# A change to a kernel

A Trainium2 kernel in Tile. Each change is traced through the code before it is run; then its result is given, and at the end why.

## The inputs

From the reference program:

~~~python
D_MODEL = 1024
BATCH = 1
SEQ = 512
DEPTH = 2
GRID_W = 64
ROPE_THETA = 10000.0
EPS = 1e-6
Q_BLOCK = 128
MLA_HEADS = 8
MLA_Q_LORA = 256
MLA_KV_LORA = 128
MLA_NOPE = 64
MLA_ROPE = 32
MLA_V = 64
MLA_QK = MLA_NOPE + MLA_ROPE
GQA_HEADS = 8
GQA_KV_HEADS = 2
GQA_HEAD_DIM = 64
POOL_WINDOWS = (2, 4, 8, 16)
POOL_GROUPS = 4
POOL_GROUP = 128
POOL_WIDTH = POOL_GROUPS * POOL_GROUP
N_BRANCH = 3
MLA_OUT = MLA_HEADS * MLA_V
GQA_OUT = GQA_HEADS * GQA_HEAD_DIM
D_FF = 2816
CONV_W = 3
IN_SIZES = (MLA_Q_LORA, MLA_KV_LORA, MLA_ROPE,
            GQA_HEADS * GQA_HEAD_DIM, GQA_KV_HEADS * GQA_HEAD_DIM, GQA_KV_HEADS * GQA_HEAD_DIM,
            POOL_WIDTH, N_BRANCH * D_MODEL)
IN_WIDTH = (MLA_Q_LORA + MLA_KV_LORA + MLA_ROPE
            + (GQA_HEADS + 2 * GQA_KV_HEADS) * GQA_HEAD_DIM
            + POOL_WIDTH + N_BRANCH * D_MODEL)
kernel_name = 'hybrid_mla_gqa_pool_convffn_encoder'
_drawn_inputs = setup_inputs
def setup_inputs(seed: int = 0) -> dict:
    key = jax.random.key(seed)
    ks = jax.random.split(key, 24)
    f32 = jnp.float32
    def dense(k, shape, fan_in):
        return jax.random.normal(k, shape, f32) * (fan_in ** -0.5)
    def gain(k, shape):
        return 1.0 + 0.1 * jax.random.normal(k, shape, f32)
    L = DEPTH
    conv_center = jnp.zeros((CONV_W, 1), f32).at[CONV_W // 2].set(1.0)
    return {
        'x': jax.random.normal(ks[0], (BATCH, SEQ, D_MODEL), f32),
        'attn_norm_g': gain(ks[1], (L, D_MODEL)),
        'w_in': dense(ks[2], (L, D_MODEL, IN_WIDTH), D_MODEL),
        'mla_q_norm_g': gain(ks[3], (L, MLA_Q_LORA)),
        'mla_w_uq': dense(ks[4], (L, MLA_Q_LORA, MLA_HEADS * MLA_QK), MLA_Q_LORA),
        'mla_kv_norm_g': gain(ks[5], (L, MLA_KV_LORA)),
        'mla_w_ukv': dense(ks[6], (L, MLA_KV_LORA, MLA_HEADS * (MLA_NOPE + MLA_V)), MLA_KV_LORA),
        'mla_q_head_g': gain(ks[7], (L, MLA_QK)),
        'mla_k_head_g': gain(ks[8], (L, MLA_QK)),
        'gqa_q_head_g': gain(ks[9], (L, GQA_HEAD_DIM)),
        'gqa_k_head_g': gain(ks[10], (L, GQA_HEAD_DIM)),
        'pool_w': dense(ks[11], (L, POOL_GROUPS, POOL_GROUP, POOL_GROUP), POOL_GROUP),
        'pool_scale': gain(ks[12], (L, POOL_WIDTH)),
        'w_branch_mla': dense(ks[13], (L, MLA_OUT, D_MODEL), MLA_OUT),
        'w_branch_gqa': dense(ks[14], (L, GQA_OUT, D_MODEL), GQA_OUT),
        'w_branch_pool': dense(ks[15], (L, POOL_WIDTH, D_MODEL), POOL_WIDTH),
        'w_out': dense(ks[16], (L, D_MODEL, D_MODEL), D_MODEL),
        'ffn_norm_g': gain(ks[17], (L, D_MODEL)),
        'ffn_w_up': dense(ks[18], (L, D_MODEL, 2 * D_FF), D_MODEL),
        'ffn_conv_w': conv_center[None] + 0.3 * jax.random.normal(ks[19], (L, CONV_W, 2 * D_FF), f32),
        'ffn_conv_b': 0.01 * jax.random.normal(ks[20], (L, 2 * D_FF), f32),
        'ffn_w_down': dense(ks[21], (L, D_FF, D_MODEL), D_FF),
    }
def setup_inputs(seed=0):
    import zlib
    import numpy as np
    out = dict(_drawn_inputs(seed))
    spreads = {}
    factors = {'mla_q_norm_g': 7.654,
     'mla_kv_norm_g': 4.207,
     'mla_q_head_g': 6.963,
     'mla_k_head_g': 6.554,
     'gqa_q_head_g': 8.0,
     'gqa_k_head_g': 8.0,
     'ffn_conv_b': 5.543}
    for name, (base, spread) in spreads.items():
        noise = np.random.default_rng([zlib.crc32(name.encode()), seed]).standard_normal(out[name].shape)
        drawn = base * np.exp(spread * noise) if base else spread * noise
        out[name] = __import__('jax').numpy.asarray(drawn.astype(out[name].dtype))
    for name, factor in factors.items():
        out[name] = (out[name] * factor).astype(out[name].dtype)
    return out
~~~

## The kernel

This version passes the check below. Parts that the changes do not touch are left out, as marked.

~~~python
import heapq
from contextlib import ExitStack
import numpy as np
import concourse.bass as bass
import concourse.tile as tile
from concourse import mybir
from concourse._compat import with_exitstack
F32 = mybir.dt.float32
F32R = mybir.dt.float32r
I32 = mybir.dt.int32
AF = mybir.ActivationFunctionType
ALU = mybir.AluOpType
AX = mybir.AxisListType
PSUM = bass.MemoryType.PSUM
P = 128
T = 512
D = 1024
KC = D // P
L = 2
EPS = 1e-6
GRID_W = 64
D_FF = 2816
FC = D_FF // P
WINDOWS = (2, 4, 8, 16)
SLOT = 512
NSLOT = 47
WIDE = 528
NWIDE = 5
RAW = 3
ALONE = 8
EXTRA = (("q", 2, (2, 5)), ("n", 2, (6, 7)), ("v", 1, (1, 3)))
SOONER = {1: 3 * KC, 0: 6 * KC}
LAG = {2: 1, 1: 4, 0: 8}
PRO = 0.47
MID = 5
PRE_A = 16
PRE_B = 8
LA, LAP, LAF = 3, 4, 6
# ... lines 39 to 45 stand in the diff
RSQRT_BITS = 1597463007.0
SLACK = 35
PLAN = {"gqa": (-4.2, -1.0, -0.2, 0.0, 0.65, 2.411, 4.57, 32.003),
        "mla": (-6.2, -2.9, -1.0, 0.1, 0.64, 1.678, 1.82, 35.5)}
D_ROW, D_OUT, D_IN, D_LAT = 3.4, 3.2, 4.0, 6.0
D_SUM = 2.0
D_ISSUE, D_ADD = 0.9, 4.5
REST = 0.4
W_BIAS = 2.54
C_BIAS = 0.2
PRM_AG, PRM_FG, PRM_PS, PRM_CQ, PRM_CKV = 0, 8, 16, 20, 22
PRM_W0 = 23
PRM_W1 = PRM_W0 + 2 * FC
PRM_W2 = PRM_W1 + 2 * FC
PRM_B = PRM_W2 + 2 * FC
PRM_MQ = PRM_B + 2 * FC
NPRM = PRM_MQ + 2
C_ID, C_CG, C_SG, C_CM, C_SM, C_EDGE, C_GRP, C_SEL = 0, 128, 384, 640, 768, 896, 960, 1088
NCST = C_SEL + 16
def _order(br):
    r, lag = [], LAG[br]
    for m in range(KC + lag):
        r += [(k, pos.index(m)) for k, b, pos in EXTRA if b == br and m in pos]
        if m < KC:
            r.append(("g", m))
        if m >= lag:
            r.append(("b", m - lag))
    return r
WIDTHS = {"g": [T, T], "b": [T], "q": [384, 384], "n": [256], "v": [256]}
UNITS = {"g": KC, "b": 4, "q": 4, "n": 2, "v": 2}
def _widths():
    r = [384] * KC + [T] * 8 + [T] * KC + [288] * MID + [T] + [288] * (KC - MID)
    for br in (2, 1, 0):
        late = []
        for k, _ in _order(br):
            if k in "nv":
                late = WIDTHS[k]
            else:
                r += WIDTHS[k][:1] + late + WIDTHS[k][1:]
                late = []
    return r + [T] * (2 * KC)
def _groups():
    e = np.cumsum(SIZES)
    return [(int(b - n), int(b)) for n, b in zip(SIZES, e)]
def _ffn():
    toks, late = [], []
    for g, (c0, c1) in enumerate(_groups()):
        dealt = len(late) - (KEEP * SIZES[g - 1] if g == len(SIZES) - 1 else 0)
        for n, c in enumerate(range(c0, c1)):
            if g == 0:
                toks += [("u", c, 0), ("u", c, 1)]
                continue
            now = late[:dealt * (n + 1) // (c1 - c0) - dealt * n // (c1 - c0)]
            late = late[len(now):]
            for f in FORMS:
                toks.append(("f", c, f))
                if f in SPOTS:
                    k = SPOTS.index(f)
                    toks += now[len(now) * k // len(SPOTS):len(now) * (k + 1) // len(SPOTS)]
        late += [("d", g, m, i) for m in range(KC) for i in range(c1 - c0)]
    return toks + late
def _layer_units():
# ... lines 108 to 114 stand in the diff
            r.append(("u" if tok[1] < len(SIZES) - 1 else "p", T))
# ... lines 116 to 126 stand in the diff
            units.append((u[1], first))
            continue
        if len(slots) <= KC or alone[-1] or slots[-1] + u[0] > 1024:
            slots.append(0)
            alone.append(False)
        pieces.append((len(slots) - 1, slots[-1], u[0]))
        slots[-1] += u[0]
        units.append((kind, len(pieces) - 1))
    return pieces, slots, units, alone
class Filler:
    def __init__(self, gen, total):
        self.gen, self.total, self.done = gen, total, 0
    def step(self):
        if self.done < self.total:
            next(self.gen)
            self.done += 1
            return True
        return False
    def upto(self, target):
        while self.done < min(self.total, round(target)):
            self.step()
    def finish(self):
        self.upto(self.total)
        for _ in self.gen:
            raise AssertionError("more units than said")
class Clock:
    SEM = 0.15
    def __init__(self):
        self.now, self.n, self.heap, self.busy = 0.0, 0, [], False
        self.fin, self.free, self.ready = 0.0, {}, {}
        self.source = self.last = None
    def at(self, dt, fn):
        heapq.heappush(self.heap, (self.now + dt, self.n, fn))
        self.n += 1
    def took(self, engine, cost):
        start = self.now + (0.0 if self.source is None else 0.13 if self.source == engine else self.SEM)
        self.free[engine] = max(start, self.free.get(engine, 0.0)) + cost
        self.last = engine
        self.fin = max(self.fin, self.free[engine])
    def pop(self):
        t, _, fn = heapq.heappop(self.heap)
        keep, self.now = self.now, t
        busy, self.busy = self.busy, True
        self.fin = t
        fn()
        self.busy = busy
        self.now = keep
    def to(self, t):
        if self.busy:
            return
        while self.heap and self.heap[0][0] <= max(t, self.now):
            self.pop()
        self.now = max(t, self.now)
    def done(self, *key):
        self.ready[key] = self.fin + self.SEM
    def need(self, *keys):
        for k in keys:
            while k not in self.ready:
                self.pop()
            self.to(self.ready[k])
    def has(self, *keys):
        return all(self.ready.get(k, 1e9) <= self.now for k in keys)
    def chain(self, *steps, after=0.2, pace=0.0):
        def go(n, source=None):
            if n == len(steps):
                return
            keys, fn = steps[n] if isinstance(steps[n], tuple) else ((), steps[n])
            late = [self.ready.get(k, self.now + 0.5) for k in keys]
            if late and max(late) > self.now:
                self.at(max(late) - self.now, lambda: go(n))
                return
            self.fin, self.source, self.last = self.now, source, None
            fn()
            source, self.source = self.last, None
            self.at(max(pace, self.fin - self.now), lambda: go(n + 1, source))
        self.at(after, lambda: go(0))
    def drain(self):
        while self.heap:
            self.pop()
class Engine:
    TABLE = {AF.Exp: 2, AF.Tanh: 2, AF.Silu: 3}
    def __init__(self, ck, eng, kind):
        self.ck, self.eng, self.kind, self.table = ck, eng, kind, 0
    def _count(self, ap, per, fixed):
        n = 1
        for d in ap.shape[1:]:
            n *= d
        self.ck.took(self.kind, fixed + per * n)
    def activation(self, out, in_, func, **k):
        t = self.TABLE.get(func)
        if t and t != self.table and not (t == 2 and func is AF.Tanh and self.table == 3):
            self.table = t
            self.ck.took(self.kind, 1.28)
        self._count(out, 0.00084, 0.09 + 0.09 * (len(k) > 0))
        return self.eng.activation(out, in_, func, **k)
    def _two(self, out, *a):
        self._count(out, *((0.14, 0.1) if ALU.pow in a else (0.002145, 0.127) if self.kind == "Pool" else (0.00105, 0.07)))
    def tensor_tensor(self, out, *a):
        self._two(out, *a)
        return self.eng.tensor_tensor(out, *a)
    def scalar_tensor_tensor(self, out, *a):
        self._two(out)
        return self.eng.scalar_tensor_tensor(out, *a)
    def tensor_reduce(self, out, in_, *a, **k):
        self._two(in_)
        return self.eng.tensor_reduce(out, in_, *a, **k)
    def tensor_scalar(self, out, *a):
        self._count(out, *((0.0043, 0.2) if self.kind == "Pool" else (0.00055, 0.07)))
        return self.eng.tensor_scalar(out, *a)
    def tensor_copy(self, out, in_, psum=False):
        self._count(out, 0.00105 if psum else 0.00053, 0.07)
        return self.eng.tensor_copy(out, in_)
    def reciprocal(self, out, in_):
        self._count(out, 0.0084, 0.07)
        return self.eng.reciprocal(out, in_)
    def transpose(self, out, in_):
        self._two(out)
        return self.eng.transpose(out, in_)
    def memset(self, out, v):
        self._count(out, 0.0003, 0.06)
        return self.eng.memset(out, v)
@with_exitstack
def trunk(ctx: ExitStack, tc: tile.TileContext, x, w, prm, gb, cst, out):
    nc = tc.nc
    ctx.enter_context(tc.manual_schedule())
    ck = Clock()
    at, need, done, chain = ck.at, ck.need, ck.done, ck.chain
    V, A, G = Engine(ck, nc.vector, "DVE"), Engine(ck, nc.scalar, "ACT"), Engine(ck, nc.gpsimd, "Pool")
    PE, SY = nc.tensor, nc.sync
    cp = ctx.enter_context(tc.tile_pool(name="cp", bufs=1))
    rawp = ctx.enter_context(tc.tile_pool(name="rawp", bufs=RAW))
    hlp = ctx.enter_context(tc.tile_pool(name="hlp", bufs=LA + 3))
    sp = ctx.enter_context(tc.tile_pool(name="sp", bufs=NSLOT))
    wp = ctx.enter_context(tc.tile_pool(name="wp", bufs=NWIDE))
    sm = ctx.enter_context(tc.tile_pool(name="sm", bufs=2))
    pp = ctx.enter_context(tc.tile_pool(name="pp", bufs=1, space=PSUM))
    dp = ctx.enter_context(tc.tile_pool(name="dp", bufs=1, space=bass.MemoryType.DRAM))
    uid = [0]
    def slot(name, dt=F32):
        uid[0] += 1
        t = sp.tile([P, SLOT], dt, tag="s", name=f"{name}_{uid[0]}")
        return t
    def wide(name):
        uid[0] += 1
        return wp.tile([P, WIDE], F32, tag="w", name=f"{name}_{uid[0]}")
    def small(name, shape, dt=F32, bufs=2):
        uid[0] += 1
        t = sm.tile(shape, dt, tag=name, name=f"{name}_{uid[0]}", bufs=bufs)
        return t
    nbank = {"acc": 2, "S": 1, "ST": 2, "AV": 2, "mi": 1}
    banks = {k: [0.0] * n for k, n in nbank.items()}
    def ps(tag):
        while not banks[tag]:
            ck.pop()
        ck.to(heapq.heappop(banks[tag]))
        uid[0] += 1
        t = pp.tile([P, T], F32, tag=tag, name=f"ps_{tag}_{uid[0]}", bufs=nbank[tag])
        return t
    def soonest(*tags):
        for t in tags:
            while not banks[t]:
                ck.pop()
        return min(tags, key=lambda t: banks[t][0])
    def free(tag):
        heapq.heappush(banks[tag], ck.fin + ck.SEM)
    def f(ap):
        return ap.bitcast(F32)
    pieces, swidth, units, alone = _stream()
    soff = np.concatenate([[0], np.cumsum(swidth)]) * P
# ... lines 296 to 302 stand in the diff
        SY.dma_start(t[:, :swidth[i]], w[int(soff[i]):int(soff[i + 1])].rearrange("(p c) -> p c", p=P))
        raws[i] = t
        held[kinds[i]] += 1
        st["dma"] += 1
    def w_until(i):
        while st["dma"] <= min(i, len(swidth) - 1):
            w_dma()
    def w_free(i):
        def go():
            held[kinds[i]] -= 1
            if i < KC:
                w_until(i + RAW)
            else:
                while st["dma"] < len(swidth) and held[kinds[st["dma"]]] < room[kinds[st["dma"]]]:
                    w_dma()
        at(ck.fin - ck.now, go)
    def pair(j, own=False):
        if own:
            return slot("fh", F32R), slot("fl", F32R)
        return (hlp.tile([P, T], F32R, tag="wh", name=f"wh{j}"), hlp.tile([P, T], F32R, tag="wl", name=f"wl{j}"))
    def by_transfer(hi, lo, r):
        A.activation(hi, r, AF.Copy)
        A.activation(lo, f(hi), AF.Copy, scale=-1.0)
        ck.free["Pool"] = max(ck.free.get("Pool", 0.0), ck.fin + ck.SEM)
        ck.took("Pool", D_ISSUE)
        nc.gpsimd.dma_start(f(lo), r, accum_op=ALU.add)
        ck.fin += D_ADD
    def w_split():
        j = st["split"]
        kind, pi = units[j]
        st["split"] += 1
        if kind not in "pu":
            w_form(j, kind, pi)
            return
        sl, off, wd = pieces[pi]
        w_until(sl)
        r = raws[sl][:, off:off + wd]
        hi, lo = halves[j] = pair(j)
        ck.fin = ck.now
        if kind == "u":
            by_transfer(hi[:, :wd], lo[:, :wd], r)
        else:
            if j == 0:
                V.tensor_copy(hi[:, :wd], r)
            else:
                A.activation(hi[:, :wd], r, AF.Copy)
            e = V if j < KC + 3 else pick(W_BIAS, ck.fin + ck.SEM)
# ... lines 350 to 360 stand in the diff
        if form in ("11", "12", "22"):
            hi, lo = halves[j] = pair(j, True)
            by_transfer(hi[:, :T], lo[:, :T], {"11": a11, "12": a12, "22": a22}[form])
            done("w", j)
            return
        hi, lo = halves[j] = pair(j)
        if form == "2":
            second[pi] = slot("s2")[:, :T]
        s2 = second.get(pi)
        dst, x, y, op, keys, gone = {
            "1": (a21, a21, a22, ALU.add, [], None),
            "2": (s2, a21, a11, ALU.subtract, [("sum", pi, "1")], 0),
            "4": (a12, a12, s2, ALU.subtract, [("sum", pi, "2")], None),
            "3": (s2, a22, s2, ALU.subtract, [("sum", pi, "4"), ("form", pi, "2")], 3)}[form]
        def total():
            V.tensor_tensor(dst, x, y, op)
            done("sum", pi, form)
            if gone is not None:
                w_free(sl[gone])
        def low():
            V.tensor_tensor(lo[:, :T], dst, f(hi[:, :T]), ALU.subtract)
            done("w", j)
            done("form", pi, form)
            if form == "4":
                w_free(sl[1])
            if form == "2":
                w_free(sl[2])
        chain((keys, total), lambda: A.activation(hi[:, :T], dst, AF.Copy), low, after=0.0)
    def pick(bias, t=0.0):
        t = max(t, ck.now)
        dve, pool = (max(t, ck.free.get(e, 0.0)) for e in ("DVE", "Pool"))
        return V if dve + 0.61 + bias < pool + 1.18 else G
    def w_ahead(j):
        while st["split"] <= min(j, len(units) - 1):
            w_split()
    def wnext():
        j = st["use"]
        kinds_ = [units[min(j + i, len(units) - 1)][0] for i in (0, LAP, LAF)]
        n = LAF if any(k not in "pu" for k in kinds_) else LAP if "u" in kinds_[:2] else LA
        w_ahead(j + n if j > LA else j)
        st["use"] += 1
        need(("w", j))
        return halves.pop(j)
    def mm(o, lhsT, rhs, start, stop, again=False):
        PE.matmul(o, lhsT=lhsT, rhs=rhs, start=start, stop=stop, skip_group_check=again)
        n = rhs.shape[-1]
        ck.to(ck.now + (n / 2400.0 + 0.0133 if st["ffn"] else max(0.107, n / 2370.0)))
    def turn(o, src):
        PE.transpose(o, src, ident)
        ck.to(ck.now + 0.107)
    def mm3(o, lh, ll, rh, rl, start, stop, again=False):
        mm(o, lh, rh, start, False, again)
        mm(o, lh, rl, False, False, again)
        mm(o, ll, rh, False, stop, again)
    XM = cp.tile([P, KC, T], F32, tag="XM", name="XM")
    HH = cp.tile([P, KC, T], F32R, tag="HH", name="HH")
    HL = cp.tile([P, KC, T], F32R, tag="HL", name="HL")
    unit = cp.tile([P, P], F32R, tag="unit", name="unit")
    C = cp.tile([P, NCST], F32, tag="C", name="C")
    xsp = dp.tile([KC, P, T], F32, tag="xsp", name="xsp")
    ident = C[:, C_ID:C_ID + P]
    mhalf = cp.tile([P, 1], F32, tag="mhalf", name="mhalf")
    keep = cp.tile([P, 1], F32, tag="keep", name="keep")
    mp = ctx.enter_context(tc.tile_pool(name="mp", bufs=4))
    prms = []
    for l in range(L):
        t = cp.tile([P, NPRM], F32, tag=f"prm{l}", name=f"prm{l}")
        prms.append(t)
    def split(hi, lo, src, scale=None, eng=None):
        steps = []
        if scale is None:
            steps.append(lambda: A.activation(hi, src, AF.Copy))
            steps.append(lambda: (eng or V).tensor_tensor(lo, src, f(hi), ALU.subtract))
        else:
            steps.append(lambda: A.activation(hi, src, AF.Copy, scale=scale))
            steps.append(lambda: V.scalar_tensor_tensor(lo, src, scale, f(hi), ALU.mult, ALU.subtract))
        return steps
    def norm_steps(gen, kc, g, sq):
        xk = XM[:, kc, :]
        hh, hl = HH[:, kc, :], HL[:, kc, :]
# ... lines 441 to 466 left out
    def norm_begin(gen, sq):
        t, part = slot("sqT"), small("prt", [P, 16])
        parts[gen] = part
        chain(([("sq", gen, kc) for kc in range(KC)], lambda: V.transpose(t[:, :T], sq[:, :T])),
              lambda: V.tensor_reduce(part, t[:, :T].rearrange("p (j r) -> p j r", r=32), AX.X, ALU.add),
              lambda: done("prt", gen), after=0.0)
    def norm_finish(gen, out, force=False):
# ... lines 474 to 477 left out
        mm(s2[:, :16], C[:, C_GRP:C_GRP + P], parts.pop(gen), True, True)
# ... lines 479 to 490 left out
        chain(mean, lambda: G.tensor_tensor(a, a, bc(mhalf, [P, 16]), ALU.pow), tokens, rows, after=0.3)
# ... lines 492 to 504 left out
    def rope_steps(dst, src, cs, sn, shape, half, eng2, eng=None):
        hold = []
        def parts():
# ... lines 508 to 513 left out
            hold.append(t2v)
# ... lines 515 to 524 left out
    def layer(l, sq, xsrc):
# ... lines 526 to 553 left out
        else:
            chain(([("rt", G1)], tables), after=20.0)
        def tok_major(banks, wd, between=None):
            for kc in range(KC):
# ... lines 558 to 561 left out
                if st["use"] == 1:
# ... lines 563 to 565 left out
                    continue
# ... lines 567 to 611 left out
        def pool_steps(g, acc, tag):
# ... lines 613 to 617 left out
            def evac():
# ... lines 619 to 622 left out
                wins.append(p)
            def window(step):
# ... lines 625 to 630 left out
                wins.append(nx)
            def mix():
# ... lines 633 to 641 left out
                chain(*tail, after=ck.fin - ck.now)
            st_ = [([("rbc", G1)], evac)]
            step = 2
            while step <= WINDOWS[g]:
                st_.append(lambda step=step: window(step))
# ... lines 647 to 655 left out
        def lat_turn():
            d = dp.tile([4, P, 384], F32, tag=f"dl{l}", name=f"dl{l}")
            trs, tos = [], []
            def turn_block(b):
                trs.append(slot("tr"))
# ... lines 661 to 664 left out
            def get(j):
# ... lines 666 to 669 left out
                chain(*split(lat[j][0][:, :T], lat[j][1][:, :T], to[:, :T], col(PRM_CQ + j)),
                      lambda: done("latT", l, j), after=D_LAT)
# ... lines 672 to 675 left out
            chain(*steps, *[lambda j=j: get(j) for j in (2, 0, 1)], after=0.1)
# ... lines 677 to 681 left out
        for b in range(4):
            v = slot("vg", F32R)
            VG.append((v[:, 0:256].rearrange("p (h f) -> p h f", f=P), vg0[:, b]))
        for j in range(2):
            KAB.append((slot("ka", F32R), slot("kb", F32R)))
# ... lines 687 to 694 left out
        def gq_square(b):
# ... lines 696 to 701 left out
            chain(sums, after=ck.fin - ck.now + 0.1)
        def gq_rope(b):
# ... lines 704 to 709 left out
            chain(add, lambda: done("gqr", l, b), after=ck.fin - ck.now)
# ... lines 711 to 740 left out
        def gk_evac():
            for b in range(4):
                A.activation(gkn[:, b * P:b * P + P], kvb[b][:, 0:P], AF.Copy, scale=rtok(b))
            chain(*rope_steps(heads(gk1), heads(gkn), *(
                bc(tabs[1][:, o:o + 256].rearrange("p (b f) -> p b f", b=4)[:, :, None, :], [P, 4, 2, 64])
                for o in (0, 256)), [P, 4, 2, 64], 32, V), lambda: done("gkr", l), after=ck.fin - ck.now)
# ... lines 747 to 757 left out
        def kv_evac(b):
# ... lines 759 to 768 left out
            chain(lo, after=ck.fin - ck.now + 0.1)
        chain(gk_evac, gk_square, gk_sum, *rsqrt_steps(ssr[:, 32:40], 8, ("ssk", l)), ([("gkr", l)], gk_norm))
        chain(*[lambda b=b: kv_evac(b) for b in range(4)], after=2.0)
# ... lines 772 to 790 left out
        def gates(br, okey, odst, mode):
# ... lines 792 to 801 left out
            def branch(m):
# ... lines 803 to 811 left out
                t = hold.pop(m)
                def product():
                    dst = XM[:, m, :] if mode == "first" else t[:, :T]
# ... lines 815 to 821 left out
                if mode == "first":
# ... lines 823 to 830 left out
            for k, m in _order(br):
                if k in mla_make:
                    extra, tick, when = mla_make[k](m), 0, k
                    continue
                work = branch(m) if k == "b" else gate(m)
                more, first = True, tick
                while more:
                    n = tick - first
# ... lines 839 to 894 left out
        def make_n(g):
# ... lines 896 to 906 left out
            lat.append((slot("cph", F32R), slot("cpl", F32R)))
# ... lines 908 to 912 left out
            chain(by_keys, after=2.0)
# ... lines 914 to 955 left out
        def v_out(g, p, acc):
            vs = []
            for i in range(2):
# ... lines 959 to 964 left out
                vs.append((vh, v0, acc[:, 256 * i:256 * i + 256].rearrange("p (h f) -> p h f", f=64)))
# ... lines 966 to 997 left out
        def mla_turn(what, h):
            m = (MQ if what == "tq" else MK)[h // 4]
            chain(([("mq" if what == "tq" else "mk", l, h // 4)], lambda: None),
                  *block_turn(what, h, [(0, 4, m[:, :, h % 4, :])], 3), after=0.0)
        def attention(kind, fill, okey, odst):
            gqa = kind == "gqa"
            hs, ot = {}, []
            kd = P if gqa else 96
            def key(*k):
                return (kind, l) + k
            def t_q(h):
# ... lines 1009 to 1012 left out
                qf = turned.pop(("tq", h))
# ... lines 1014 to 1017 left out
                chain(lambda: A.activation(qf[0:96, :T], qf[0:96, :T], AF.Copy, scale=gcol[0:96]),
                      lambda: A.activation(qa[0:96, :T], qf[0:96, :T], AF.Copy), lo, after=0.0)
            def t_pair(h):
                if h:
                    need(("tp", l, h))
                    tp = turned.pop(("tp", h))[:, :T]
# ... lines 1024 to 1030 left out
                for i in range(2):
# ... lines 1032 to 1043 left out
                    steps.append((hi, lo))
                chain(steps[0][0], steps[1][0], steps[0][1], steps[1][1])
            def go_turn(h):
# ... lines 1047 to 1049 left out
                elif h in (2, 4, 6):
                    chain(([("gqn", l, b) for b in range(4)], lambda: None),
                          *block_turn("tp", h, [(b, 1, gqo[b][:, None, 64 * h:64 * h + P]) for b in range(4)], 4),
                          after=0.0)
            def t_k(h):
# ... lines 1055 to 1058 left out
                kf = turned.pop(("tk", h))
# ... lines 1060 to 1067 left out
                chain(hi, lo, after=0.0)
# ... lines 1069 to 1136 left out
            def av_lo(h, k):
                s = hs[h]
                need(key("pl", h, k))
                mm(s["av"], vals(h, k)[0], s.pop(("p", k))[1][:, :T], False, False)
# ... lines 1141 to 1145 left out
            def o_out(h):
                s = hs.pop(h)
# ... lines 1148 to 1183 left out
            tt, tq, tk, s0, ds, ah, al, end = PLAN[kind]
            for h in range(8):
                p0 = 4.0 * (h - 1)
                plan += [(p0 + tq, t_q, (h,)), (p0 + tk, t_k, (h,))]
                if h > gqa:
                    plan.append((p0 + tt, go_turn, (h,)))
# ... lines 1190 to 1192 left out
                plan.append((p0 + 7 + al + REST, av_rest, (h,)))
# ... lines 1194 to 1212 left out
            def waiting(fn, *args):
                keys, tag = waits(fn, *args)
                tags = (tag,) if isinstance(tag, str) else tag or ()
                return not ck.has(*keys) or bool(tags) and not any(banks[t] and banks[t][0] <= ck.now for t in tags)
            f0, first = fill.done, plan[0][0]
            for pos, fn, args in plan:
                target = f0 + (fill.total - f0) * min(1.0, (stretch(pos) - stretch(first)) / (end - stretch(first)))
# ... lines 1220 to 1225 left out
        def units(br):
            return sum(UNITS[k] for k, _ in _order(br))
        rest = {br: Filler(gates(br, *a), units(br)) for br, a in ((1, ("og", ogqa, "add")), (0, ("om", omla, "last")))}
# ... lines 1229 to 1237 left out
        fa = Filler(beside(gates(2, "op", opool, "first"), 1), units(2) + SOONER[1])
        fa.upto(PRE_A)
        while not ck.has(("gkn", l)) and fa.step():
            pass
        gk_turn()
        chain(rotary, lambda: V.tensor_reduce(kss, kj_, AX.X, ALU.add),
              *rope_steps(krr, krt, tabm[:, 256:384].rearrange("p (b f) -> p b f", b=4),
                          tabm[:, 384:512].rearrange("p (b f) -> p b f", b=4), [P, 4, 32], 16, G),
              lambda: done("krr", l), after=20.0)
        while not ck.has(*[("gqn", l, b) for b in range(4)]) and fa.step():
            pass
        attention("gqa", fa, "og", ogqa)
        mla_turn("tq", 0)
        mla_turn("tk", 0)
        fb = Filler(beside(left(rest[1]), 0), units(1) - SOONER[1] + SOONER[0])
        fb.upto(PRE_B)
        while not ck.has(("tq", l, 0)) and fb.step():
            pass
        attention("mla", fb, "om", omla)
        rest[0].finish()
        sq = slot("sq")
        tags = ("acc", "ST", "AV", "mi", "S")
        for m in range(KC):
            tag = tags[m % 3]
            acc = ps(tag)
            for kc in range(KC):
                if kc % 4 == 0:
                    wh, wl = wnext()
                need(("mrg", l, kc))
                ws = slice((kc % 4) * P, (kc % 4) * P + P)
                mm3(acc, wh[:, ws], wl[:, ws], merged[kc][0][:, :T], merged[kc][1][:, :T], kc == 0, kc == KC - 1)
            def resid(m=m, acc=acc, tag=tag):
                V.scalar_tensor_tensor(XM[:, m, :], acc, 0.5, XM[:, m, :], ALU.mult, ALU.add)
                free(tag)
            chain(resid, *norm_steps(G2, m, col(PRM_FG + m), sq))
        act = {}
        gated = {}
        fin = {}
        st["ffn"] = True
        groups = _groups()
        norm_begin(G2, sq)
        forms = {}
        def build_forms():
            for q in range(4):
                m = mp.tile([P, 3, T], F32R, tag="m", name=f"tf{l}{q}")
                forms["raw", q] = m
                for n, name in enumerate(("11", "12", "4")):
                    forms[name, q] = m[:, n, :]
                for name in ("1", "22", "2", "3"):
                    forms[name, q] = slot("tf", F32R)[:, :T]
            hn, tt = {}, {}
            lo, hi = slice(0, 256), slice(256, 512)
            def normed(k):
                hn[k] = slot("hn")[:, :T]
                V.scalar_tensor_tensor(hn[k], XM[:, k, :], col(PRM_FG + k), fin["rbc"][:, :T], ALU.mult, ALU.mult)
                done("hn", l, k)
            def sums(q):
                a, b = hn[2 * q], hn[2 * q + 1]
                t = tt[q] = (slot("tt")[:, :T], slot("tt")[:, :T])
                V.tensor_tensor(t[0][:, lo], a[:, hi], a[:, lo], ALU.subtract)
                V.tensor_tensor(t[1][:, lo], b[:, hi], a[:, hi], ALU.subtract)
                V.tensor_tensor(t[0][:, hi], b[:, hi], t[0][:, lo], ALU.subtract)
                V.tensor_tensor(t[1][:, hi], b[:, lo], t[0][:, hi], ALU.subtract)
                done("tt", l, q)
            def cut(name, q):
                n = "tt"
                if name == "11":
                    src, dh, dl, n = lambda: hn[2 * q][:, lo], forms[name, q][:, lo], forms[name, q][:, hi], "hn"
                elif name == "12":
                    m = forms["raw", q]
                    src, dh, dl, n = (lambda: hn[2 * q + 1].rearrange("p (a b) -> p a b", a=2)), m[:, 1:3, lo], m[:, 1:3, hi], "hn"
                else:
                    i, h = {"1": (0, lo), "2": (0, hi), "3": (1, lo), "22": (1, hi)}[name]
                    src, dh, dl = lambda: tt[q][i][:, h], forms[name, q][:, lo], forms[name, q][:, hi]
                def low():
                    V.tensor_tensor(dl, src(), f(dh), ALU.subtract)
                    done("tf", l, name, q)
                    if name == "12":
                        done("tf", l, "4", q)
                key = ("tt", l, q) if n == "tt" else ("hn", l, 2 * q + (name == "12"))
# ... lines 1318 to 1324 stand in the diff
            i = c - groups[g][0]
            if g in PLACE and PLACE[g] + i < KC:
                return HH[:, PLACE[g] + i, :], HL[:, PLACE[g] + i, :]
            if g < len(groups) - 1:
                return slot("ah", F32R)[:, :T], slot("al", F32R)[:, :T]
            uid[0] += 1
            return wp.tile([P, WIDE], F32R, tag="w", name=f"ah_{uid[0]}")[:, :T], slot("al", F32R)[:, :T]
        def convolve(c, part, u):
            ci = c + part * FC
            a = slot("a")
            steps = [
                lambda: A.activation(a[:, :T], u[:, :T], AF.Identity, bias=col(PRM_B + ci),
                                     scale=col(PRM_W1 + ci)),
                lambda: V.scalar_tensor_tensor(a[:, 1:T], u[:, 0:T - 1], col(PRM_W0 + ci), a[:, 1:T],
                                               ALU.mult, ALU.add),
                lambda: V.scalar_tensor_tensor(a[:, 0:T - 1], u[:, 1:T], col(PRM_W2 + ci), a[:, 0:T - 1],
                                               ALU.mult, ALU.add)]
            if part == 0:
                def gate():
                    A.activation(a[:, :T], a[:, :T], AF.Silu)
                    gated[c] = a
                    done("gate", l, c)
                return steps + [gate]
            ah, al = act[c] = keep_act(c)
            def prod():
                V.tensor_tensor(a[:, :T], a[:, :T], gated.pop(c)[:, :T], ALU.mult)
            return steps + [([("gate", l, c)], prod), *split(ah, al, a[:, :T], eng=G if c < SIZES[0] - 1 else V), lambda: done("act", l, c)]
        def plain(c, part):
            n = 2 * c + part
            tag = tags[n % 3]
            acc = ps(tag)
            for i, _ in enumerate(feat_major(acc, G2)):
                norm_finish(G2, fin, n == 2 and i == 6)
            u = slot("u")
            def scale():
                V.tensor_tensor(u[:, :T], acc, fin["rbc"][:, :T], ALU.mult)
                free(tag)
            chain(([("rbc", G2)], scale), *convolve(c, part, u))
        quad = {}
        def product(c, name):
            if name == "11":
                quad["u"], quad["v"] = slot("u"), slot("u")
                quad["s"] = [slot("sx") for _ in range(2)]
                quad["a"] = ps("acc")
            if name in ("12", "1", "22"):
                quad[name] = ps({"12": "ST", "1": "AV", "22": "ST"}[name])
            if name == "2":
                need(("s1", l, c))
            if name == "4":
                need(("s5", l, c))
            if name == "3":
                need(("s2", l, c))
            bank = quad[{"11": "a", "2": "a", "3": "a", "4": "1"}.get(name, name)]
            o = bank[:, 0:256]
            wh, wl = wnext()
            for q in range(4):
                need(("tf", l, name, q))
                ws, d = slice(q * P, q * P + P), forms[name, q]
                mm3(o, wh[:, ws], wl[:, ws], d[:, 0:256], d[:, 256:512], q == 0 and name in ("11", "12", "1", "22"),
                    q == 3, name not in ("12", "22"))
            u, v, (sa, sb) = quad["u"], quad["v"], quad["s"]
            lo, hi = slice(0, 256), slice(256, 512)
            def aside(dst, key, tag=None):
                def go():
                    A.activation(dst, o, AF.Copy)
                    if tag:
                        free(tag)
                    done(key, l, c)
                chain(go)
            def add(dst, other, tag=None):
                def go():
                    V.tensor_tensor(dst, o, other, ALU.add)
                    if tag:
                        free(tag)
                return go
            if name == "11":
                aside(sa[:, lo], "s1")
            elif name == "12":
                chain(([("s1", l, c)], add(u[:, lo], sa[:, lo], "ST")))
            elif name == "1":
# ... lines 1405 to 1424 left out
        def down(g, m, i):
# ... lines 1426 to 1433 left out
            if ends and last and m == KC - 1:
# ... lines 1435 to 1440 left out
                else:
                    state["tail"].append((kc, wh[:, ws], wl[:, ws]))
# ... lines 1443 to 1466 left out
        for kind, *tok in _ffn():
            {"u": plain, "f": product, "d": down}[kind](*tok)
# ... lines 1469 to 1505 left out
    for kc in range(KC):
        chain(*norm_steps(0, kc, prms[0][:, PRM_AG + kc:PRM_AG + kc + 1], None)[:2], after=3.4 + 1.27 * kc)
        at(9.0 + 1.27 * kc, lambda kc=kc: square(kc, sqt[kc]))
    chain(*[([("sqt", kc)], lambda kc=kc: sum_up(kc, sqt[kc])) for kc in range(KC)], after=11.0)
# ... lines 1510 to 1513 left out
    assert st["use"] == len(units), st
# ... lines 1515 to 1519 left out
def _pack_weights(i):
    res = []
    for l in range(L):
# ... lines 1523 to 1553 left out
        for kind, *tok in _ffn():
            if kind == "u":
                c, part = tok
                o = D_FF * part + c * P
                res += _cut(_blocks(up[:, o:o + P], KC))
            elif kind == "f" and tok[1] == FORMS[0]:
                for o in (0, D_FF):
                    b = _blocks(up[:, o + tok[0] * P:o + tok[0] * P + P], KC).reshape(P, KC // 2, 2, P)
                    res += [b[:, :, k].reshape(P, T) for k in range(2)]
            elif kind == "d":
                g, m, k = tok
                c0, c1 = _groups()[g]
                if (m * (c1 - c0) + k) % 4 == 0:
                    at = [divmod(m * (c1 - c0) + k + n, c1 - c0) for n in range(4)]
                    res.append(np.concatenate([dn[(c0 + k_) * P:(c0 + k_ + 1) * P, m_ * P:m_ * P + P]
                                               for m_, k_ in at], axis=1))
    pieces, swidth, _, _ = _stream()
    assert [a.shape[1] for a in res] == [wd for _, _, wd in pieces]
    slots = [[] for _ in swidth]
    for (sl, _, _), a in zip(pieces, res):
        slots[sl].append(a)
    return np.concatenate([np.concatenate(a, axis=1).reshape(-1) for a in slots])
# ... lines 1576 to 1591 left out
def _tables(rot):
# ... lines 1593 to 1598 left out
    def tok(a):
        return a.astype(np.float32).reshape(4, P, rot).transpose(1, 0, 2).reshape(P, 4 * rot)
    return tok(np.concatenate([c, c], axis=1)), tok(np.concatenate([-s, s], axis=1))
# ... lines 1602 to 1615 left out
def kernel(**inputs):
# ... lines 1617 to 1628 left out
    aps = {n: nc.dram_tensor(n, a.shape, mybir.dt.from_np(a.dtype), kind="ExternalInput").ap()
           for n, a in arrays.items()}
    aps["out"] = nc.dram_tensor("out", (KC, P, T), F32, kind="ExternalOutput").ap()
# ... lines 1632 to 1636 left out
~~~

## The check

Each version is built for the chip and then run in the instruction-level simulator with its race detector on. The run must end, and the outputs must be finite and agree with the reference within bounds. A version can fail by a data race, a semaphore race, a deadlock, NaN or inf, wrong values, a read of memory that it has not written, or a refusal by the build. The simulator fills memory that was never written with NaN and refuses most reads of bytes that still belong to an earlier tile. Tile gives a tile its slot at its first write; tiles of one tag take their slots in the order in which the code first writes them, while other ready work may be reordered; a deadlock over slots is found when the kernel is built. The race detector takes semaphore waits and drains, with what follows from them, as order. Queue order serves between TensorE's matmuls and transposes, except in the row-tile case below; on another engine it does not order a compute instruction's write after an earlier compute instruction's read, whatever the distance. It also counts as data races, when nothing orders them, two engines on one PSUM bank and 32-partition quadrant, reads included; two matmuls from different row tiles of one tiling mode into one bank and quadrant; and two Pool instructions in which different Q7 cores both read or both write the same 16 partitions, the cores being counted from each operand's start partition. A wait on an engine's compute instruction covers its earlier compute instructions. Most reads of SBUF or PSUM bytes last written under another tensor's name are refused, padding included.

## Change 1, to the kernel above

~~~diff
--- before.py
+++ after.py
@@ -39,7 +39,7 @@
 SIZES = (6, 5, 4, 4, 3)
 PLACE = {1: 0, 2: 5, 3: 0}
 KEEP = 2
-PACE_H, PACE_F = 1.9, 1.0
+PACE_H, PACE_F = 0.9, 0.8
 FORMS = ("11", "12", "1", "22", "2", "4", "3")
 SPOTS = ("22", "2", "4", "3")
 END = object()
@@ -108,7 +108,7 @@
     r = [("p", wd) for wd in _widths()]
     for tok in _ffn():
         if tok[0] == "u":
-            r += [("u", T)] * 2
+            r += [("u", T), ("p" if tok[2] else "u", T)] + [("q",)]
         elif tok[0] == "f":
             r.append(tok)
         elif (tok[2] * SIZES[tok[1]] + tok[3]) % 4 == 0:
@@ -116,11 +116,22 @@
     return r
 def _stream():
     pieces, slots, units, alone = [], [], [], []
+    early, plain = [], 0
     for kind, *u in _layer_units() * L:
+        if kind == "q":
+            plain = (plain + 1) % (2 * SIZES[0])
+            if plain and plain >= 2 * SIZES[0] - 8:
+                early.append(len(slots))
+                slots.append(T)
+                alone.append(True)
+            continue
         if kind == "f":
             if u[1] == FORMS[0]:
                 first = len(pieces)
                 for _ in range(4):
+                    if early:
+                        pieces.append((early.pop(0), 0, T))
+                        continue
                     pieces.append((len(slots), 0, T))
                     slots.append(T)
                     alone.append(True)
@@ -296,7 +307,7 @@
     st = {"dma": 0, "split": 0, "use": 0, "ffn": False}
     raws, halves, second = {}, {}, {}
     kinds = [2 if i < KC else int(a) for i, a in enumerate(alone)]
-    held, room = [0, 0, 0], [RAW, 4, KC]
+    held, room = [0, 0, 0], (RAW, ALONE, KC)
     def w_dma():
         i = st["dma"]
         t = rawp.tile([P, 1024], F32, tag="raw", name=f"raw{i}") if kinds[i] == 0 else slot("raw")
@@ -350,11 +361,10 @@
             ck.free[e.kind] = max(ck.free.get(e.kind, 0.0), ck.fin + ck.SEM)
             e.tensor_tensor(lo[:, :wd], r, f(hi[:, :wd]), ALU.subtract)
         done("w", j)
-        if pi + 1 == len(pieces) or pieces[pi + 1][0] > sl:
+        if pi + 1 == len(pieces) or pieces[pi + 1][0] != sl:
             w_free(sl)
     def w_form(j, form, pi):
         sl = [pieces[pi + n][0] for n in range(4)]
-        room[1] = ALONE if any(u[0] not in "pu" for u in units[j + 1:j + 24]) else 4
         w_until(sl[3])
         a11, a12, a21, a22 = (raws[i][:, :T] for i in sl)
         ck.fin = ck.now
@@ -1318,7 +1328,7 @@
                 return [([key], lambda: A.activation(dh, src(), AF.Copy)), low]
             chain(*[z for q in range(4) for z in (lambda q=q: normed(2 * q), lambda q=q: normed(2 * q + 1), lambda q=q: sums(q))],
                   after=0.0, pace=PACE_H)
-            chain(*[z for name in FORMS if name != "4" for q in range(4) for z in cut(name, q)], after=0.3, pace=PACE_F)
+            chain(*[z for name in ("11", "12", "1", "2", "22", "3") for q in range(4) for z in cut(name, q)], after=0.3, pace=PACE_F)
         chain(([("rbc", G2)], build_forms), after=3.0)
         def keep_act(c):
             g = next(i for i, (c0, c1) in enumerate(groups) if c0 <= c < c1)
~~~

### Trace

**Step 1. The hunks.**
- H1: `PACE_H, PACE_F` go from 1.9, 1.0 to 0.9, 0.8. They pace the `normed`/`sums` chain and the `cut` chain. Tag "s".
- H2: each `plain` token yields units ("u",T), then ("p" if `tok[2]` else "u",T), plus a marker ("q",).
- H3: `_stream` reserves "alone" weight slots at the markers (`early`) and hands them to later form pieces. It touches `slots`, `alone`, `pieces` and the layout of `w`.
- H4: `room` becomes the constant (3, 8, 8).
- H5: the free test in `w_split` goes from `> sl` to `!= sl`.
- H6: the update of `room[1]` in `w_form` is removed.
- H7: the cut order swaps "2" and "22".

**Step 2. The markers (H2, H3).** `SIZES[0]` is 6, so group 0 has 12 "u" tokens and 12 markers per layer. `plain = (plain + 1) % 12` runs 1, 2, …, 11, 0. The test `plain and plain >= 2 * SIZES[0] - 8` holds for 4 to 11, which gives 8 early slots of width 512. The twelfth marker resets `plain` to 0 for layer 1. The branch ends in `continue`, so a marker adds no unit and no piece.

Chunk 6 (form "11") pops four early slots and chunk 7 pops the other four. Chunks 8 to 21 append fresh slots as before. `early` is empty at the end of each layer.

**Step 3. Do packed and plain pieces stay apart?** Each token has two pieces of 512. After a marker that reserves an early slot, `alone[-1]` is True, so the next piece opens a new slot. The second piece joins it, since 512 + 512 is not above 1024. With R for a raw slot and E for an early slot, the order is …R4, E1, R5, E2, …, R11, E8, R12, then the four slots of chunk 8. The "d" pieces come later, and `late` is dealt from group 1 on.

A "d" piece of group 0 can arrive during chunk 6, when `slots[-1]` is R12 at 1024. It overflows and opens a new slot.

**Step 4. Is the packing consistent?** `_pack_weights` builds `res` in piece order, asserts `[a.shape[1] for a in res] == [wd for _, _, wd in pieces]`, and places each array by `slots[sl].append(a)`. The piece order is unchanged and only `sl` and, for some "d" pieces, the offset differ. `soff` is the cumulative sum of `swidth` in slot order, which matches the final concatenation. Each early slot receives exactly one piece of width 512 at offset 0.

**Step 5. The free test (H5).** The last piece of R12 is followed by the piece on E1, whose index is lower. The old `>` would be false there, while `!=` is true, so R12 is freed once.

A raw slot could be freed twice if form pieces stood between two of its pieces.
- Chunk 6: R12 is full before the pieces on E1 to E4.
- Chunk 7: `dealt` = 8·6 = 48 tokens over 5 chunks, so chunk 6 gets `48*1//5` = 9 tokens, indices 0 to 8. A "d" unit arises where `(m*6 + i) % 4 == 0`, at indices 0, 4 and 8, so three pieces. They fill slot Da (512+512) and half of Db.
- The pieces on E5 to E8 follow and append no slot, so `slots[-1]` is still Db at 512 with `alone[-1]` False.
- Chunk 7 then gets 10 tokens under the shrinking `late`, indices 9 to 18, with pieces at 12 and 16. The piece at 12 satisfies 512 + 512 ≤ 1024 and joins Db at offset 512.

Db therefore holds two pieces that are not adjacent in `pieces`.

**Step 6. What follows for Db?** For its first piece, `pieces[pi + 1][0]` is E5, which differs from Db, so `w_free(Db)` runs. For its second piece, the next is the piece at index 16 in a new slot Dc, so `w_free(Db)` runs again. `go` does `held[kinds[i]] -= 1` twice for one `w_dma`. From then on `held[0]` is one too low, and the loop `held < room` admits four live raw tiles against `bufs=RAW` = 3. Layer 1 adds a second unit of error.

`w_free` does not remove `raws[i]`, so the second piece still reads the right tile. The data is not lost, because Tile hands a slot over only after every reader of the old tile.

**Step 7. Does the fourth tile close a cycle?** An early `SY.dma_start` into a "raw" tile waits for the release of an older raw tile, and later transfers on the Sync queue may sit behind it. The older tile's readers are `A.activation` and either the accumulating transfer or a subtract into a `pair(j)`. They need slots of "wh"/"wl" (6 each), which earlier matmuls free.

Slots load in index order by `st["dma"]`. After E8 that order equals first use, so the loop runs as follows.
- When Db is freed early, Db is live and Dc has already been loaded.
- The next slots are the four alone slots of chunk 8, gated by `held[1] < 8`.
- Raw slots after that hold two pieces per chunk at most, and they are interleaved with four alone slots per chunk.
- Among the weight slots, a blocked raw load of slot n+3 holds back only those with a higher index. Slot n's readers need only units before them, whose slots have lower indices.

No cycle forms in the FFN. In the mixing part of layer 1, raw slots are consecutive: the load of slot n+3 waits for the split of slot n, which depends on earlier units. It could matter only if another Sync transfer that those units need were queued behind the load. The DRAM turns (`block_turn`, `lat_turn`) have their issuing lines left out. They feed attention, and the filler matmuls that free "wh" stand among attention matmuls on TensorE, so such a cycle is possible but not shown.

**Step 8. Pressure on tag "s" (H1, H3, H4).** The pool has 47 slots of [128,512]. Early slots load from about the start of group 0 on and stay live until chunks 6 and 7.

The old code raised `room[1]` only inside `w_form`. Its form slots loaded at the end of group 0, four at first. Now up to 8 raw tiles of tag "s" are live during group 0. Beside them stand:
- up to 12 `ah`/`al` tiles, since group 0 is not in `PLACE`;
- 16 "tf" tiles;
- `hn`, up to 8, and `tt`, up to 8, which are written sooner at pace 0.9;
- `u`, `a` and `gated`.

Of the 8 `tt` tiles, the four `tt[q][0]` live until "2" is cut and the four `tt[q][1]` until "22" and "3" are cut. The cuts run about 40 steps at 0.8 or more, some 35 µs, against 12 tokens of 24 matmuls at 0.23 µs, about 65 µs. The forms therefore finish near token 7, with about 6 act tiles and 7 or 8 early slots live. The peak is near 16 + 4 + 6 + 8 + 6 = 40, plus a few `hn`. At the end of group 0 it is 16 + 12 + 8 + about 5 = 41. Both are under 47. Chunks 6 and 7 add the `quad` and `own` pairs under the same cap of 8 raw tiles that held before.

**Step 9. The cut order (H7).** "2" reads `tt[q][0][:, hi]` and "22" reads `tt[q][1][:, hi]`. Both are written in `sums` and gated by ("tt", l, q), and `product` waits on ("tf", l, name, q). The six names are all present, and "4" is marked by "12".

**Step 10. The kind "p" (H2).** The second piece of part 1 is split by `A.activation` and a `tensor_tensor` subtract on V or G, all in SBUF, which is legal for both engines. `lo` is r − hi in either path.

**Step 11. Forecast.** The values and the packing close, and Tile orders every new access. The double free of Db is real, but it only issues raw loads early. It turns into a deadlock only through Sync transfers whose lines are left out, or through exhausting tag "s", which the count puts at about 41 of 47. The riskiest new access is the second read of `raws[Db]` after its first `w_free`; it stays valid because `r = raws[sl][:, off:off + wd]` names the same tile, which Tile keeps until that read. A pass is expected, with deadlock as the main alternative.

Verdict before the run: it passes the check (chance of passing: 62 in 100).

### Result

The version deadlocked.

~~~text
DeadlockException: Deadlock detected!
Tile raw172_8650 (needed by I-8651, InstDMACopy from kernel.py::314) is waiting for a slot of tag 'raw' of pool 'rawp' (bufs=3); all of that tag's slots are held by raw169_8478, raw170_8502, raw171_8600.
If the tiles on a line above must be live at the same time, raise bufs= for their tag or give some of them another tag.
  line 1642, in kernel: with tile.TileContext(nc) as tc:
~~~

## Trying a fix

Steps 5 and 6 found it. Counted from `_stream`, Db is slot 89, freed twice through `!= sl`. Layer 1 starts at slot 168, so `held[0]` reads 2 while raw169 to raw171 are live, and raw172 is issued as a fourth tile against `bufs=3`.

~~~diff
--- before.py
+++ after.py
@@ -362,5 +362,5 @@
             e.tensor_tensor(lo[:, :wd], r, f(hi[:, :wd]), ALU.subtract)
         done("w", j)
-        if pi + 1 == len(pieces) or pieces[pi + 1][0] != sl:
+        if all(piece[0] != sl for piece in pieces[pi + 1:]):
             w_free(sl)
     def w_form(j, form, pi):
~~~

Each slot is now released once, at its last piece, so `held[0]` equals the number of live raw tiles and raw172 is issued only after a reader-complete tile. Slot 87 is still freed, and the early slots keep their own frees in `w_form`. Slot 89 stays held into chunk 7, which only delays later loads. Tag "s" in layer 1 remains the main risk: the first fault may hide an exhausted pool there, though layer 0 repeats the same layout. Chance of passing: 83 in 100.

The patched version passed the check.

The run confirms that one release per slot, at its last piece, removes the stop; it also shows that tag "s" holds out in layer 1. The patch cures the fault, and was not run on a chip. All hunks stay, with H5's test rewritten. Given up is only the early release of slot 89 after its first piece, and that of its counterpart in layer 1. `_stream` could instead open a new slot after a form chunk. No hunk was tested alone.

## Why change 1 failed

The rule comes from the code: `held` must match the pool, with one `w_free` for each `w_dma`. In the original kernel every form chunk appended alone slots, so `alone[-1]` kept a slot's pieces adjacent and the look at the next piece found the last one. Likely the held tiles' release needs work queued behind the early load; that closing edge is not printed.

The build emits no program.

On a chip. The build stops while the instructions are being ordered, so no program exists and nothing reaches a chip.

The trace in hindsight. Steps 5 and 6 found the double free and the fourth raw tile. Step 11 discounted it: "it only issues raw loads early". Step 7 assumed, unchecked, that the readers of a slot need only earlier weight units, called a cycle in layer 1 "possible but not shown", and looked for it at the attention turns. The recount puts the stop earlier, at the first slots of layer 1. Its "two pieces per chunk at most" is also false: chunks 9, 11 and 13 get three, and raw slots 163 to 172 follow one another with no alone slot between. Step 3's order, "R12, then the four slots of chunk 8", leaves out Da, Db and Dc, which steps 5 and 6 then find.

The printed code showed the stake. The kernel runs under `tc.manual_schedule()`, `room[0]` equals `bufs=RAW` with no spare, and nothing restores `held[0]`. Later raw loads of both layers can therefore be issued while three tiles are live. A lasting breach of the kernel's own guard should have ranked above a pass.

Step 8 miscounts the cuts: 6 names × 4 × 2 is 48 steps, about 38 µs, not 40 steps. Tag "s", which it cleared and step 11 kept as a possible deadlock, was not the fault; the patched version keeps the eight early slots and the paces, and passes.

To carry over. When a change reorders which slot a piece lands in, count the frees per slot against the loads. Where a hand-kept counter gates loads into a pool whose `bufs` equals its limit, one extra free is grounds to forecast a deadlock over slots.
